# Per-chunk transpose and modulation step of a fused gated-convolution mixer kernel

A Trainium2 kernel in raw Bass for eight cores, reviewed for correctness before it was run.

## The reference

~~~python
import jax, jax.numpy as jnp
from jax import lax
import numpy as np
D_MODEL = 1024
BATCH = 8
SEQ = 8192
DEPTH = 1
DEC_BATCH = 32
DEC_SEQ = 2048
PAST_LEN = 128
MIX_WIDTH = D_MODEL
W_A = MIX_WIDTH // 2
W_B = MIX_WIDTH - W_A
HEAD_DIM = 64
N_HEADS_A = W_A // HEAD_DIM
N_HEADS_B = W_B // HEAD_DIM
CONV_A = 3
CONV_B = 31
RMS_EPS = 1e-6
LN_EPS = 1e-5
IN_COLS = 4 * W_A + 3 * W_B
SPLITS = (W_A, 2 * W_A, 3 * W_A, 4 * W_A, 4 * W_A + W_B, 4 * W_A + 2 * W_B)
kernel_name = "hybrid_gated_conv_conformer_encoder"
def rmsnorm(x, g):
    xf = x.astype(jnp.float32)
    y = xf * lax.rsqrt(jnp.mean(xf * xf, axis=-1, keepdims=True) + RMS_EPS)
    return (y * g.astype(jnp.float32)).astype(x.dtype)
def dwconv(x, w):
    k = w.shape[0]
    pad = k // 2
    return lax.conv_general_dilated(
        x, w[:, None, :].astype(x.dtype), window_strides=(1,), padding=[(pad, pad)],
        dimension_numbers=("NWC", "WIO", "NWC"), feature_group_count=x.shape[-1])
def head_layernorm(x, g, b):
    bsz, L, _ = x.shape
    xf = x.astype(jnp.float32).reshape(bsz, L, N_HEADS_B, HEAD_DIM)
    mu = jnp.mean(xf, axis=-1, keepdims=True)
    var = jnp.mean(jnp.square(xf - mu), axis=-1, keepdims=True)
    y = ((xf - mu) * lax.rsqrt(var + LN_EPS)).reshape(bsz, L, W_B)
    return (y * g.astype(jnp.float32) + b.astype(jnp.float32)).astype(x.dtype)
def mixer_layer(x, c, norm_g, w_ada, b_ada, w_in, conv_a_w, conv_b_w, conv_b_b, ln_g, ln_b, w_out):
    mod = jax.nn.silu(c) @ w_ada + b_ada
    shift, scale, gate = jnp.split(mod, 3, axis=-1)
    h = rmsnorm(x, norm_g) * (1.0 + scale[:, None, :]) + shift[:, None, :]
    p = h @ w_in
    a_in, a_b, a_c, a_z, b_v, b_g, b_z = jnp.split(p, SPLITS, axis=-1)
    y_a = a_b * dwconv(a_c * a_in, conv_a_w) * jax.nn.silu(a_z)
    u = b_v * jax.nn.sigmoid(b_g)
    u = dwconv(u, conv_b_w) + conv_b_b
    y_b = jax.nn.silu(head_layernorm(u, ln_g, ln_b)) * jax.nn.silu(b_z)
    y = jnp.concatenate([y_a, y_b], axis=-1) @ w_out
    return x + gate[:, None, :] * y
def run_trunk(x, c, norm_g, w_ada, b_ada, w_in, conv_a_w, conv_b_w, conv_b_b, ln_g, ln_b, w_out, final_g):
    for l in range(DEPTH):
        x = mixer_layer(x, c, norm_g[l], w_ada[l], b_ada[l], w_in[l], conv_a_w[l],
                        conv_b_w[l], conv_b_b[l], ln_g[l], ln_b[l], w_out[l])
    return rmsnorm(x, final_g)
def setup_inputs(seed: int = 0) -> dict:
    key = jax.random.key(seed)
    ks = jax.random.split(key, 16)
    f32 = jnp.float32
    D = D_MODEL
    x_prompt = jax.random.normal(ks[0], (BATCH, SEQ, D), f32)
    x_sample = jax.random.normal(ks[1], (DEC_BATCH, DEC_SEQ, D), f32)
    c_prompt = jax.random.normal(ks[2], (BATCH, D), f32)
    c_sample = jax.random.normal(ks[3], (DEC_BATCH, D), f32)
    norm_g = 1.0 + 0.02 * jax.random.normal(ks[4], (DEPTH, D), f32)
    w_ada = jax.random.normal(ks[5], (DEPTH, D, 3 * D), f32) * (D ** -0.5)
    b_ada = 0.02 * jax.random.normal(ks[6], (DEPTH, 3 * D), f32)
    w_in = jax.random.normal(ks[7], (DEPTH, D, IN_COLS), f32) * (D ** -0.5)
    conv_a_w = jax.random.normal(ks[8], (DEPTH, CONV_A, W_A), f32) * (CONV_A ** -0.5)
    conv_b_w = jax.random.normal(ks[9], (DEPTH, CONV_B, W_B), f32) * (CONV_B ** -0.5)
    conv_b_b = 0.02 * jax.random.normal(ks[10], (DEPTH, W_B), f32)
    ln_g = 1.0 + 0.02 * jax.random.normal(ks[11], (DEPTH, W_B), f32)
    ln_b = 0.02 * jax.random.normal(ks[12], (DEPTH, W_B), f32)
    w_out = jax.random.normal(ks[13], (DEPTH, MIX_WIDTH, D), f32) * (MIX_WIDTH ** -0.5)
    final_g = 1.0 + 0.02 * jax.random.normal(ks[14], (D,), f32)
    return {"x_prompt": x_prompt, "x_sample": x_sample, "c_prompt": c_prompt, "c_sample": c_sample,
            "norm_g": norm_g, "w_ada": w_ada, "b_ada": b_ada, "w_in": w_in,
            "conv_a_w": conv_a_w, "conv_b_w": conv_b_w, "conv_b_b": conv_b_b,
            "ln_g": ln_g, "ln_b": ln_b, "w_out": w_out, "final_g": final_g}
def reference(x_prompt, x_sample, c_prompt, c_sample, norm_g, w_ada, b_ada, w_in,
              conv_a_w, conv_b_w, conv_b_b, ln_g, ln_b, w_out, final_g):
    y_prompt = run_trunk(x_prompt, c_prompt, norm_g, w_ada, b_ada, w_in, conv_a_w,
                         conv_b_w, conv_b_b, ln_g, ln_b, w_out, final_g)
    y_sample = run_trunk(x_sample, c_sample, norm_g, w_ada, b_ada, w_in, conv_a_w,
                         conv_b_w, conv_b_b, ln_g, ln_b, w_out, final_g)
    return (y_prompt, y_sample)
~~~

## The kernel before

This version read memory that it had not written, or went out of bounds:

~~~text
RuntimeError: Attempt to read data for psum tensor pb7 (id: 8) accessed memory that's partially uninitialized
~~~

~~~python
import contextlib
import numpy as np
import concourse.bass as bass
import concourse.mybir as mybir
from concourse.bass_utils import run_bass_kernel_spmd
F32 = mybir.dt.float32
BF16 = mybir.dt.bfloat16
AF = mybir.ActivationFunctionType
ALU = mybir.AluOpType
D = 1024
NT = 512
WA_ = 512
INC = 3584
KB = 31
KA = 3
NQ = 8
UW = NT + 32
XW = NT + 4 * (NQ - 1)
RMS_EPS = 1e-6
LN_EPS = 1e-5
N_CORES = 8
SEQ_TILES = (16, 4, 4, 4, 4)
class Tracker:
    ENGINES = ("tensor", "vector", "scalar", "gpsimd", "sync")
    def __init__(self, nc, stack):
        self.nc = nc
        self.stack = stack
        self.sems = {}
        self.count = {}
        self.streams = {e: [] for e in self.ENGINES}
        self.waited = {e: {} for e in self.ENGINES}
        self.lastw = {}
        self.readers = {}
        self.pending = {e: [] for e in self.ENGINES}
        self.nsem = 0
        self.clock = 0
        self.touch = {}
        for e in ("tensor", "vector", "scalar", "gpsimd"):
            self._sem(e)
    def _sem(self, key):
        if key not in self.sems:
            self.nsem += 1
            self.sems[key] = self.stack.enter_context(self.nc.semaphore("sm%d" % self.nsem))
            self.count[key] = 0
        return self.sems[key]
    def _need(self, eng, evs):
        need = {}
        for ev in evs:
            if ev is None:
                continue
            k, v = ev
            if v > need.get(k, 0):
                need[k] = v
        for k, v in need.items():
            if self.waited[eng].get(k, 0) >= v:
                continue
            self.waited[eng][k] = v
            sem = self.sems[k]
            self.streams[eng].append(lambda e, sem=sem, v=v: e.wait_ge(sem, v))
    def _deps(self, eng, reads, writes):
        evs = []
        for b in reads:
            evs.append(self.lastw.get(b))
        for b in writes:
            evs.append(self.lastw.get(b))
            evs.extend(self.readers.get(b, ()))
        return evs
    def _touch(self, reads, writes):
        self.clock += 1
        for b in reads:
            self.touch[b] = self.clock
        for b in writes:
            self.touch[b] = self.clock
    def op(self, eng, fn, reads=(), writes=(), signal=True):
        self._touch(reads, writes)
        self._need(eng, self._deps(eng, reads, writes))
        self.pending[eng].append((tuple(reads), tuple(writes)))
        if signal:
            self.count[eng] += 1
            v = self.count[eng]
            sem = self.sems[eng]
            self.streams[eng].append(lambda e, fn=fn, sem=sem: fn(e).then_inc(sem, 1))
            ev = (eng, v)
            for rs, ws in self.pending[eng]:
                for b in rs:
                    self.readers.setdefault(b, []).append(ev)
                for b in ws:
                    self.lastw[b] = ev
                    self.readers[b] = []
            self.pending[eng] = []
        else:
            self.streams[eng].append(lambda e, fn=fn: fn(e))
    def dma(self, eng, fn, reads=(), writes=(), semkey=None):
        self._touch(reads, writes)
        self._sem(semkey)
        self._need(eng, self._deps(eng, reads, writes))
        self.count[semkey] += 16
        v = self.count[semkey]
        sem = self.sems[semkey]
        self.streams[eng].append(lambda e, fn=fn, sem=sem: fn(e).then_inc(sem, 16))
        ev = (semkey, v)
        for b in reads:
            self.readers.setdefault(b, []).append(ev)
        for b in writes:
            self.lastw[b] = ev
            self.readers[b] = []
        return ev
    def emit(self):
        with self.nc.Block() as block:
            for name in self.ENGINES:
                stream = self.streams[name]
                if not stream:
                    continue
                def body(e, stream=stream):
                    for f in stream:
                        f(e)
                getattr(block, name)(body)
class Ring:
    def __init__(self, name, bufs, tracker):
        self.name, self.bufs, self.t = name, bufs, tracker
        self.pinned = set()
    def next(self, pin=False):
        cands = [j for j in range(len(self.bufs)) if j not in self.pinned]
        j = min(cands, key=lambda j: self.t.touch.get((self.name, j), -1 + 0.001 * j))
        self.t.clock += 1
        self.t.touch[(self.name, j)] = self.t.clock
        if pin:
            self.pinned.add(j)
        return self.bufs[j], (self.name, j)
    def unpin(self, key):
        self.pinned.discard(key[1])
def build_nc(seq_tiles=SEQ_TILES):
    nseq = len(seq_tiles)
    ntiles = sum(seq_tiles)
    tile_seq, tile_first, tile_last = [], [], []
    for s, n in enumerate(seq_tiles):
        for t in range(n):
            tile_seq.append(s)
            tile_first.append(t == 0)
            tile_last.append(t == n - 1)
    nc = bass.Bass("TRN2", target_bir_lowering=False)
    x_d = nc.dram_tensor("x", [ntiles * NT, D], F32, kind="ExternalInput").ap()
    cT_d = nc.dram_tensor("cT", [D, nseq], F32, kind="ExternalInput").ap()
    ng_d = nc.dram_tensor("ngT", [128, 8], F32, kind="ExternalInput").ap()
    wada_d = nc.dram_tensor("w_ada", [D, 3 * D], F32, kind="ExternalInput").ap()
    bada_d = nc.dram_tensor("b_ada", [1, 3 * D], F32, kind="ExternalInput").ap()
    win_d = nc.dram_tensor("w_in", [D, INC], F32, kind="ExternalInput").ap()
    ca_d = nc.dram_tensor("caT", [128, 4 * KA], F32, kind="ExternalInput").ap()
    wsel_d = nc.dram_tensor("wsel", [128, 4 * 4 * NQ], F32, kind="ExternalInput").ap()
    cbb_d = nc.dram_tensor("cbbT", [128, 4], F32, kind="ExternalInput").ap()
    lng_d = nc.dram_tensor("lngT", [128, 4], F32, kind="ExternalInput").ap()
    lnb_d = nc.dram_tensor("lnbT", [128, 4], F32, kind="ExternalInput").ap()
    wout_d = nc.dram_tensor("w_out", [D, D], F32, kind="ExternalInput").ap()
    fg_d = nc.dram_tensor("fg", [1, D], F32, kind="ExternalInput").ap()
    y_d = nc.dram_tensor("y", [ntiles * NT, D], F32, kind="ExternalOutput").ap()
    gate_d = nc.dram_tensor("gate_scratch", [nseq, D], F32).ap()
    with contextlib.ExitStack() as st:
        def sb(name, shape, dt):
            return st.enter_context(nc.sbuf_tensor(name, shape, dt))
        def ps(name, shape, dt):
            return st.enter_context(nc.psum_tensor(name, shape, dt))
        T = Tracker(nc, st)
        w_in_sb = sb("w_in_sb", [128, 8, INC], BF16)
        w_out_sb = sb("w_out_sb", [128, 8, D], BF16)
        WC = sb("WC", [128, 4, 4, NQ, 32], BF16)
        dg = sb("dg", [128, 32], F32)
        wsel = sb("wsel_sb", [128, 4, 4, NQ], F32)
        Bm = sb("Bm", [128, 128], BF16)
        Bn = sb("Bn", [128, 128], BF16)
        ident = sb("ident", [128, 128], BF16)
        identf = sb("identf", [128, 128], F32)
        Cm = sb("Cm", [128, 128], F32)
        ones = sb("ones", [128, 8], F32)
        mhalf = sb("mhalf", [128, 4], F32)
        cT_sb = sb("cT_sb", [128, 8, nseq], F32)
        thc = sb("thc", [128, 8, nseq], F32)
        scT = sb("scT", [128, 8, nseq], F32)
        ngT = sb("ngT_sb", [128, 8], F32)
        caT = sb("caT_sb", [128, 4 * KA], F32)
        cbb = sb("cbb_sb", [128, 4], F32)
        lng = sb("lng_sb", [128, 4], F32)
        lnb = sb("lnb_sb", [128, 4], F32)
        cbs = sb("cbs", [128, 4], F32)
        gsT = sb("gsT", [128, 8, nseq], F32)
        shT = sb("shT", [128, 8, nseq], F32)
        fg_bc = sb("fg_bc", [128, D], F32)
        gate_bc = sb("gate_bc", [128, D], F32)
        xs = sb("xs", [128, 4, D], BF16)
        dmy = sb("dmy", [128, 2], F32)
        hT = sb("hT", [128, 8, NT], BF16)
        yT2 = [sb("yT%d" % i, [128, 8, NT], BF16) for i in range(2)]
        u_sb = [sb("u%d" % i, [128, 4, UW], BF16) for i in range(2)]
        X = sb("X", [128, 4, 4, XW], BF16)
        t1_sb = [sb("t1%d" % i, [128, 4, NT + 2], BF16) for i in range(2)]
        ga = sb("ga", [128, 4, NT], BF16)
        gb2 = [sb("gb%d" % i, [128, 4, NT], BF16) for i in range(2)]
        sqr = Ring("sq", [sb("sq%d" % i, [128, NT], BF16) for i in range(4)], T)
        ssA = sb("ssA", [128, 4], F32)
        msA = sb("msA", [128, 4], F32)
        rsA = sb("rsA", [128, 4], F32)
        ssE = sb("ssE", [128, 8], F32)
        msE = sb("msE", [128, 8], F32)
        rsE = sb("rsE", [128, 8], F32)
        XB = Ring("xb", [sb("xb%d" % i, [128, D], F32) for i in range(6)], T)
        TP = Ring("tp", [sb("tp%d" % i, [128, NT], F32) for i in range(5)], T)
        PB = Ring("pb", [ps("pb%d" % i, [128, NT], F32) for i in range(8)], T)
        cur = {"eidx": 0}
        def mk_ident(t, key):
            T.op("gpsimd", lambda e: e.memset(t[:], 0.0), writes=[key])
            T.op("gpsimd", lambda e: e.affine_select(out=t[:], in_=t[:], compare_op=ALU.not_equal, fill=1.0,
                                                     base=0, pattern=[[-1, 128]], channel_multiplier=1),
                 reads=[key], writes=[key])
        wcnt = {"n": 0}
        def load_w_block(kind, blk):
            for kc in range(8):
                load_w_piece(kind, blk, kc)
        def load_w_piece(kind, blk, kc):
            if True:
                stg, skey = TP.next()
                if kind == "in":
                    src = win_d[kc * 128:(kc + 1) * 128, blk * NT:(blk + 1) * NT]
                    dst = w_in_sb[:, kc, blk * NT:(blk + 1) * NT]
                    wkey = ("w_in", blk)
                else:
                    src = wout_d[kc * 128:(kc + 1) * 128, blk * NT:(blk + 1) * NT]
                    dst = w_out_sb[:, kc, blk * NT:(blk + 1) * NT]
                    wkey = ("w_out", blk)
                T.dma("sync", lambda e, stg=stg, src=src: e.dma_start(out=stg[:], in_=src), writes=[skey], semkey=("tpl", skey[1]))
                wcnt["n"] += 1
                if wcnt["n"] % 2 == 0:
                    T.op("vector", lambda e, stg=stg, dst=dst: e.tensor_copy(out=dst, in_=stg[:]), reads=[skey], writes=[wkey])
                else:
                    T.op("scalar", lambda e, stg=stg, dst=dst: e.activation(out=dst, in_=stg[:], func=AF.Copy), reads=[skey], writes=[wkey])
        mk_ident(ident, "ident")
        mk_ident(identf, "identf")
        def mk_block(t, key, val, diag=None):
            T.op("gpsimd", lambda e: e.memset(t[:], val), writes=[key])
            T.op("gpsimd", lambda e: e.affine_select(out=t[:, 0:64], in_=t[:, 0:64], compare_op=ALU.is_ge, fill=0.0,
                                                     base=63, pattern=[[0, 64]], channel_multiplier=-1),
                 reads=[key], writes=[key])
            T.op("gpsimd", lambda e: e.affine_select(out=t[:, 64:128], in_=t[:, 64:128], compare_op=ALU.is_ge, fill=0.0,
                                                     base=-64, pattern=[[0, 64]], channel_multiplier=1),
                 reads=[key], writes=[key])
            if diag is not None:
                T.op("gpsimd", lambda e: e.affine_select(out=t[:], in_=t[:], compare_op=ALU.not_equal, fill=diag,
                                                         base=0, pattern=[[-1, 128]], channel_multiplier=1),
                     reads=[key], writes=[key])
        mk_block(Cm, "Cm", -1.0 / 64, diag=63.0 / 64)
        mk_block(Bm, "Bm", 1.0 / 64)
        mk_block(Bn, "Bn", -1.0 / 64)
        T.op("gpsimd", lambda e: e.memset(dg[:], 0.0), writes=["dg"])
        for k4 in range(4):
            T.op("gpsimd", lambda e, k4=k4: e.affine_select(out=dg[:], in_=dg[:], compare_op=ALU.not_equal, fill=0.5,
                                                            base=-32 * k4, pattern=[[-1, 32]], channel_multiplier=1),
                 reads=["dg"], writes=["dg"])
        for i_ in range(2):
            T.op("gpsimd", lambda e, i_=i_: e.memset(u_sb[i_][:], 0.0), writes=[("u", i_)])
        T.op("gpsimd", lambda e: e.memset(ones[:], 1.0), writes=["ones"])
        T.op("gpsimd", lambda e: e.memset(mhalf[:], -0.5), writes=["mhalf"])
        small = [(cT_sb, cT_d.rearrange("(k p) s -> p k s", p=128), "cT"), (ngT, ng_d, "ngT"), (caT, ca_d, "caT"),
                 (wsel, wsel_d.rearrange("p (j g q) -> p j g q", j=4, g=4), "wsel"), (cbb, cbb_d, "cbb"), (lng, lng_d, "lng"), (lnb, lnb_d, "lnb")]
        for t, d, key in small:
            T.dma("sync", lambda e, t=t, d=d: e.dma_start(out=t[:], in_=d), writes=[key], semkey=("ld", key))
        bstage = [(fg_bc, "fg_bc"), (gate_bc, "gate_bc"), (gate_bc, "gate_bc")]
        def load_bias(third):
            t, key = bstage[third]
            T.dma("sync", lambda e: e.dma_start(out=t[0:1, :], in_=bada_d[0:1, third * D:(third + 1) * D]),
                  writes=[key], semkey=("ldb", third))
        load_bias(0)
        load_bias(1)
        T.op("scalar", lambda e: e.activation(out=thc[:], in_=cT_sb[:], func=AF.Tanh, scale=0.5), reads=["cT"], writes=["thc"])
        T.op("vector", lambda e: e.scalar_tensor_tensor(out=scT[:], in0=thc[:], scalar=1.0, in1=cT_sb[:], op0=ALU.add, op1=ALU.mult),
             reads=["thc", "cT"], writes=["scT"])
        T.op("vector", lambda e: e.tensor_scalar(out=scT[:], in0=scT[:], scalar1=0.5, scalar2=None, op0=ALU.mult),
             reads=["scT"], writes=["scT"])
        def a_load(i):
            row0 = i * NT
            for sub in range(4):
                xbuf, xkey = XB.next(pin=True)
                T.dma("sync", lambda e, xbuf=xbuf, r=row0 + sub * 128: e.dma_start(out=xbuf[:], in_=x_d[r:r + 128, :]),
                      writes=[xkey], semkey=("xl", xkey[1]))
                a_prep.bufs[sub] = (xbuf, xkey)
        def a_square(i, sub):
            xbuf, xkey = a_prep.bufs[sub]
            T.op("scalar", lambda e: e.activation(out=xs[:, sub, :], in_=xbuf[:], func=AF.Square, accum_out=ssA[:, sub:sub + 1]),
                 reads=[xkey], writes=[("xs", sub), "ssA"])
        def a_scale(i):
            T.op("vector", lambda e: e.tensor_scalar(out=msA[:], in0=ssA[:], scalar1=1.0 / D, scalar2=RMS_EPS, op0=ALU.mult, op1=ALU.add),
                 reads=["ssA"], writes=["msA"])
            T.op("gpsimd", lambda e: e.tensor_tensor(out=rsA[:], in0=msA[:], in1=mhalf[:], op=ALU.pow), reads=["msA", "mhalf"], writes=["rsA"])
            for sub in range(4):
                xbuf, xkey = a_prep.bufs[sub]
                T.op("gpsimd", lambda e, xbuf=xbuf, sub=sub: e.tensor_scalar(out=xs[:, sub, :], in0=xbuf[:], scalar1=rsA[:, sub:sub + 1],
                                                                             scalar2=1.0, op0=ALU.mult, op1=ALU.mult),
                     reads=[xkey, "rsA"], writes=[("xs", sub)])
                XB.unpin(xkey)
        def a_prep(i):
            a_load(i)
            for sub in range(4):
                a_square(i, sub)
            a_scale(i)
        a_prep.bufs = [None] * 4
        def mod_thirds(thirds, between):
            banks = {}
            for third in thirds:
                banks[third] = [PB.next(pin=True), PB.next(pin=True)]
            for kc in range(8):
                for third in thirds:
                    xbuf, xkey = XB.next()
                    T.dma("sync", lambda e, xbuf=xbuf, kc=kc, third=third: e.dma_start(
                        out=xbuf[:], in_=wada_d[kc * 128:(kc + 1) * 128, third * D:(third + 1) * D]),
                        writes=[xkey], semkey=("xl", xkey[1]))
                    for h in range(2):
                        bank, bkey = banks[third][h]
                        T.op("tensor", lambda e, bank=bank, xbuf=xbuf, kc=kc, h=h: e.matmul(
                            bank[0:nseq, :], lhsT=scT[:, kc, :], rhs=xbuf[:, h * NT:(h + 1) * NT], start=(kc == 0), stop=False),
                            reads=["scT", xkey], writes=[bkey], signal=(h == 1))
                    between()
            out = {}
            for third in thirds:
                t, key = bstage[third]
                for h in range(2):
                    bank, bkey = banks[third][h]
                    T.op("tensor", lambda e, bank=bank, t=t, h=h: e.matmul(
                        bank[0:nseq, :], lhsT=ones[0:1, 0:nseq], rhs=t[0:1, h * NT:(h + 1) * NT], start=False, stop=True),
                        reads=["ones", key], writes=[bkey])
            for third in thirds:
                mbuf, mkey = XB.next()
                for h in range(2):
                    bank, bkey = banks[third][h]
                    T.op("vector", lambda e, mbuf=mbuf, bank=bank, h=h: e.tensor_copy(
                        out=mbuf[0:nseq, h * NT:(h + 1) * NT], in_=bank[0:nseq, :]), reads=[bkey], writes=[mkey])
                    PB.unpin(bkey)
                out[third] = (mbuf, mkey)
            return out
        first_pieces = [("in", blk, kc) for blk in (5, 4, 0, 2) for kc in range(8)]
        def between():
            for _ in range(2):
                if first_pieces:
                    load_w_piece(*first_pieces.pop(0))
        a_prep(0)
        mb = mod_thirds([0, 1], between)
        while first_pieces:
            load_w_piece(*first_pieces.pop(0))
        modbuf = [mb[0], mb[1], None]
        T.dma("sync", lambda e: e.dma_start(out=fg_bc[:], in_=fg_d.partition_broadcast(128)), writes=["fg_bc"], semkey="ld_fg")
        def gate_part():
            load_bias(2)
            g = mod_thirds([2], lambda: None)[2]
            T.dma("sync", lambda e: e.dma_start(out=gate_d, in_=g[0][0:nseq, :]), reads=[g[1]], writes=["gate_d"], semkey="st_gate")
            load_gate(0)
        bank_sh, bkey_sh = PB.next()
        bank_sc, bkey_sc = PB.next()
        for kc in range(8):
            T.op("tensor", lambda e, kc=kc: e.transpose(out=bank_sh[:, kc * nseq:(kc + 1) * nseq],
                                                        in_=modbuf[0][0][0:nseq, kc * 128:(kc + 1) * 128],
                                                        identity=identf[0:nseq, 0:nseq]),
                 reads=[modbuf[0][1], "identf"], writes=[bkey_sh], signal=(kc == 7))
        for kc in range(8):
            T.op("tensor", lambda e, kc=kc: e.transpose(out=bank_sc[:, kc * nseq:(kc + 1) * nseq],
                                                        in_=modbuf[1][0][0:nseq, kc * 128:(kc + 1) * 128],
                                                        identity=identf[0:nseq, 0:nseq]),
                 reads=[modbuf[1][1], "identf"], writes=[bkey_sc], signal=(kc == 7))
        T.op("vector", lambda e: e.tensor_copy(out=shT[:].rearrange("p k s -> p (k s)"), in_=bank_sh[:, 0:8 * nseq]),
             reads=[bkey_sh], writes=["shT"])
        for kc in range(8):
            T.op("vector", lambda e, kc=kc: e.tensor_scalar(out=gsT[:, kc, :], in0=bank_sc[:, kc * nseq:(kc + 1) * nseq],
                                                            scalar1=1.0, scalar2=ngT[:, kc:kc + 1], op0=ALU.add, op1=ALU.mult),
                 reads=[bkey_sc, "ngT"], writes=["gsT"])
        bank_cb, bkey_cb = PB.next()
        T.op("tensor", lambda e: e.matmul(bank_cb[:, 0:4], lhsT=Cm[:], rhs=cbb[:], start=True, stop=True),
             reads=["Cm", "cbb"], writes=[bkey_cb])
        T.op("vector", lambda e: e.tensor_copy(out=cbs[:], in_=bank_cb[:, 0:4]), reads=[bkey_cb], writes=["cbs"])
        def build_conv_w():
            for j in range(4):
                T.op("vector" if j % 2 == 0 else "gpsimd", lambda e, j=j: e.tensor_tensor(
                    out=WC[:, j].rearrange("p g q c -> p (g q) c"),
                    in0=wsel[:, j].rearrange("p g q -> p (g q)").unsqueeze(2).to_broadcast([128, 4 * NQ, 32]),
                    in1=dg[:].unsqueeze(1).to_broadcast([128, 4 * NQ, 32]), op=ALU.mult),
                     reads=["dg", "wsel"], writes=[("WC", j)])
        def load_gate(s):
            T.dma("sync", lambda e: e.dma_start(out=gate_bc[:], in_=gate_d[s:s + 1, :].partition_broadcast(128)),
                  reads=["gate_d"], writes=["gate_bc"], semkey="ld_gate")
        def a_T(i):
            for kc in range(8):
                a_T_group(i, kc)
        def a_T_group(i, kc):
            s = tile_seq[i]
            bk, pkey = PB.next()
            pt = bk[:].bitcast(BF16)[:, 0:NT]
            for sub in range(4):
                T.op("tensor", lambda e, sub=sub: e.transpose(out=pt[:, sub * 128:(sub + 1) * 128],
                                                              in_=xs[:, sub, kc * 128:(kc + 1) * 128], identity=ident[:]),
                     reads=[("xs", sub), "ident"], writes=[pkey], signal=(sub == 3))
                T.op("vector", lambda e: e.tensor_scalar(out=hT[:, kc, :], in0=pt, scalar1=gsT[:, kc, s:s + 1],
                                                     scalar2=shT[:, kc, s:s + 1], op0=ALU.mult, op1=ALU.add),
                 reads=[pkey, "gsT", "shT"], writes=[("hT", kc)])
        hT_keys = [("hT", kc) for kc in range(8)]
        def mm1(col0):
            bank, bkey = PB.next()
            for kc in range(8):
                T.op("tensor", lambda e, bank=bank, kc=kc: e.matmul(bank[:], lhsT=w_in_sb[:, kc, col0:col0 + 128], rhs=hT[:, kc, :],
                                                                    start=(kc == 0), stop=(kc == 7)),
                     reads=[("w_in", col0 // NT), ("hT", kc)], writes=[bkey], signal=(kc == 7))
            return bank, bkey
        def glu(i, j):
            u = u_sb[i % 2]
            bank, bkey = mm1(2560 + j * 128)
            th, tkey = TP.next()
            T.op("scalar", lambda e: e.activation(out=th[:], in_=bank[:], func=AF.Tanh, scale=0.5), reads=[bkey], writes=[tkey])
            bank2, bkey2 = mm1(2048 + j * 128)
            T.op("vector", lambda e: e.scalar_tensor_tensor(out=u[:, j, 15:15 + NT], in0=th[:], scalar=1.0, in1=bank2[:],
                                                            op0=ALU.add, op1=ALU.mult),
                 reads=[tkey, bkey2], writes=[("u", i % 2)])
        def halo(i, bufs, name, n):
            cur_, prv = bufs[i % 2], bufs[1 - i % 2]
            ck, pk = (name, i % 2), (name, 1 - i % 2)
            if tile_first[i]:
                T.op("gpsimd", lambda e: e.memset(cur_[:, :, 0:n], 0.0), writes=[ck])
            else:
                T.op("gpsimd", lambda e: e.tensor_copy(out=prv[:, :, NT + n:NT + 2 * n], in_=cur_[:, :, n:2 * n]), reads=[ck], writes=[pk])
                T.op("gpsimd", lambda e: e.tensor_copy(out=cur_[:, :, 0:n], in_=prv[:, :, NT:NT + n]), reads=[pk], writes=[ck])
            if tile_last[i]:
                T.op("gpsimd", lambda e: e.memset(cur_[:, :, NT + n:NT + 2 * n], 0.0), writes=[ck])
        def t1_group(i, j):
            t1 = t1_sb[i % 2]
            bank, bkey = mm1(j * 128)
            ain, akey = TP.next()
            T.op("scalar", lambda e: e.activation(out=ain[:], in_=bank[:], func=AF.Copy), reads=[bkey], writes=[akey])
            bank2, bkey2 = mm1(1024 + j * 128)
            T.op("vector", lambda e: e.tensor_tensor(out=t1[:, j, 1:1 + NT], in0=bank2[:], in1=ain[:], op=ALU.mult),
                 reads=[akey, bkey2], writes=[("t1", i % 2)])
        def b2_a(j):
            bank, bkey = mm1(1536 + j * 128)
            th, tkey = TP.next()
            T.op("scalar", lambda e, th=th, bank=bank: e.activation(out=th[:], in_=bank[:], func=AF.Silu), reads=[bkey], writes=[tkey])
            bank2, bkey2 = mm1(512 + j * 128)
            T.op("vector", lambda e, th=th, bank2=bank2, j=j: e.tensor_tensor(out=ga[:, j, :], in0=bank2[:], in1=th[:], op=ALU.mult),
                 reads=[tkey, bkey2], writes=[("ga", j)])
        def b2_b(i, j):
            gb = gb2[i % 2]
            bank, bkey = mm1(3072 + j * 128)
            T.op("scalar", lambda e: e.activation(out=gb[:, j, :], in_=bank[:], func=AF.Silu), reads=[bkey], writes=[("gb", i % 2, j)])
        def conv_a(i, j):
            slot = i % 2
            t1 = t1_sb[slot]
            acc, akey = TP.next()
            T.op("vector", lambda e: e.tensor_scalar(out=acc[:], in0=t1[:, j, 0:NT], scalar1=caT[:, j * KA:j * KA + 1], scalar2=None, op0=ALU.mult),
                 reads=[("t1", slot), "caT"], writes=[akey])
            for k in (1, 2):
                T.op("vector", lambda e, k=k: e.scalar_tensor_tensor(out=acc[:], in0=t1[:, j, k:k + NT], scalar=caT[:, j * KA + k:j * KA + k + 1],
                                                                   in1=acc[:], op0=ALU.mult, op1=ALU.add),
                     reads=[("t1", slot), "caT", akey], writes=[akey])
            T.op("vector", lambda e: e.tensor_tensor(out=yT2[slot][:, j, :], in0=acc[:], in1=ga[:, j, :], op=ALU.mult),
                 reads=[akey, ("ga", j)], writes=[("yT", slot, j)])
        def x_fill(i):
            slot = i % 2
            u = u_sb[slot]
            for g in range(4):
                for k4 in range(4):
                    T.dma("sync", lambda e, g=g, k4=k4: e.dma_start(out=X[32 * k4:32 * k4 + 32, :, g, :],
                                                                    in_=u[32 * g:32 * g + 32, :, k4:k4 + XW]),
                          reads=[("u", slot)], writes=[("X", g, k4)], semkey="xfill")
        xkeys = [("X", g, k4) for g in range(4) for k4 in range(4)]
        def conv_b(j):
            bank, bkey = PB.next(pin=True)
            for q in range(NQ):
                for g in range(4):
                    T.op("tensor", lambda e, q=q, g=g: e.matmul(
                        bank[32 * g:32 * g + 32, :], lhsT=WC[:, j, g, q, :], rhs=X[:, j, g, 4 * q:4 * q + NT],
                        start=(q == 0), stop=(q == NQ - 1), tile_position=(0, 32 * g)),
                        reads=[("WC", j)] + xkeys, writes=[bkey], signal=(q == NQ - 1 and g == 3))
            zb, zkey = sqr.next(pin=True)
            T.op("scalar", lambda e: e.activation(out=zb[:], in_=bank[:], func=AF.Copy), reads=[bkey], writes=[zkey])
            return {"j": j, "bank": bank, "bkey": bkey, "zb": zb, "zkey": zkey}
        def ln_center(c):
            bank, zb = c["bank"], c["zb"]
            T.op("tensor", lambda e: e.matmul(bank[:], lhsT=Bn[:], rhs=zb[:], start=False, stop=True, skip_group_check=True),
                 reads=["Bn", c["zkey"]], writes=[c["bkey"]])
            T.op("scalar", lambda e: e.activation(out=zb[:], in_=bank[:], func=AF.Square, bias=cbs[:, c["j"]:c["j"] + 1], scale=1.0),
                 reads=[c["bkey"], "cbs"], writes=[c["zkey"]])
        def ln_var(c):
            zb = c["zb"]
            vb, vkey = PB.next(pin=True)
            T.op("tensor", lambda e: e.matmul(vb[:], lhsT=Bm[:], rhs=zb[:], start=True, stop=True), reads=["Bm", c["zkey"]], writes=[vkey])
            c["vb"], c["vkey"] = vb, vkey
            sqr.unpin(c["zkey"])
        def ln_rstd(c):
            vb, bank, j = c["vb"], c["bank"], c["j"]
            r, rkey = TP.next()
            T.op("scalar", lambda e: e.activation(out=r[:], in_=vb[:], func=AF.Ln, bias=LN_EPS, scale=1.0), reads=[c["vkey"]], writes=[rkey])
            PB.unpin(c["vkey"])
            T.op("scalar", lambda e: e.activation(out=r[:], in_=r[:], func=AF.Exp, scale=-0.5), reads=[rkey], writes=[rkey])
            T.op("vector", lambda e: e.scalar_tensor_tensor(out=bank[:], in0=bank[:], scalar=cbs[:, j:j + 1], in1=r[:], op0=ALU.add, op1=ALU.mult),
                 reads=[rkey, "cbs"], writes=[c["bkey"]])
        def ln_out(ti, c):
            bank, j = c["bank"], c["j"]
            gb, yT = gb2[ti % 2], yT2[ti % 2]
            r, rkey = TP.next()
            T.op("scalar", lambda e: e.activation(out=r[:], in_=bank[:], func=AF.Silu, scale=lng[:, j:j + 1], bias=lnb[:, j:j + 1]),
                 reads=[c["bkey"], "lng", "lnb"], writes=[rkey])
            PB.unpin(c["bkey"])
            T.op("gpsimd", lambda e: e.tensor_tensor(out=yT[:, 4 + j, :], in0=r[:], in1=gb[:, j, :], op=ALU.mult),
                 reads=[rkey, ("gb", ti % 2, j)], writes=[("yT", ti % 2, 4 + j)])
        def table_of(func, col):
            T.op("scalar", lambda e: e.activation(out=dmy[:, col:col + 1], in_=ones[:, 0:1], func=func), reads=["ones"], writes=["dmy%d" % col])
        def d_loads(i):
            row0 = i * NT
            for sub in range(4):
                xbuf, xkey = XB.next(pin=True)
                T.dma("sync", lambda e, xbuf=xbuf, r=row0 + sub * 128: e.dma_start(out=xbuf[:], in_=x_d[r:r + 128, :]),
                      writes=[xkey], semkey=("xl", xkey[1]))
                d_loads.bufs[sub] = (xbuf, xkey)
        d_loads.bufs = [None] * 4
        def stage_d(i, hooks):
            yT = yT2[i % 2]
            row0 = i * NT
            fin = []
            for sub in range(4):
                xbuf, xkey = d_loads.bufs[sub]
                for h in range(2):
                    bank, bkey = PB.next()
                    for kc in range(8):
                        T.op("tensor", lambda e, bank=bank, kc=kc, sub=sub, h=h: e.matmul(
                            bank[:], lhsT=yT[:, kc, sub * 128:(sub + 1) * 128], rhs=w_out_sb[:, kc, h * NT:(h + 1) * NT],
                            start=(kc == 0), stop=(kc == 7)),
                            reads=[("yT", i % 2, kc), ("w_out", h)], writes=[bkey], signal=(kc == 7))
                    tmp, tkey = TP.next()
                    T.op("vector", lambda e, tmp=tmp, bank=bank, h=h: e.tensor_tensor(out=tmp[:], in0=bank[:], in1=gate_bc[:, h * NT:(h + 1) * NT], op=ALU.mult),
                         reads=[bkey, "gate_bc"], writes=[tkey])
                    T.op("gpsimd", lambda e, tmp=tmp, xbuf=xbuf, h=h: e.tensor_tensor(out=xbuf[:, h * NT:(h + 1) * NT], in0=tmp[:],
                                                                                      in1=xbuf[:, h * NT:(h + 1) * NT], op=ALU.add),
                         reads=[tkey, xkey], writes=[xkey])
                    hooks.get(sub * 2 + h, lambda: None)()
                fin.append((xbuf, xkey, row0 + sub * 128))
                if len(fin) > 1:
                    d_finish(*fin.pop(0))
            while fin:
                d_finish(*fin.pop(0))
        def d_finish(xbuf, xkey, r):
            c = cur["eidx"] % 8
            cur["eidx"] += 1
            jb, jkey = TP.next()
            T.op("scalar", lambda e: e.activation(out=jb[:].bitcast(BF16), in_=xbuf[:], func=AF.Square, accum_out=ssE[:, c:c + 1]),
                 reads=[xkey], writes=[jkey, ("ssE", c)])
            T.op("vector", lambda e: e.tensor_scalar(out=msE[:, c:c + 1], in0=ssE[:, c:c + 1], scalar1=1.0 / D, scalar2=RMS_EPS,
                                                     op0=ALU.mult, op1=ALU.add), reads=[("ssE", c)], writes=[("msE", c)])
            T.op("gpsimd", lambda e: e.tensor_tensor(out=rsE[:, c:c + 1], in0=msE[:, c:c + 1], in1=mhalf[:, 0:1], op=ALU.pow),
                 reads=[("msE", c), "mhalf"], writes=[("rsE", c)])
            T.op("vector", lambda e: e.scalar_tensor_tensor(out=xbuf[:], in0=xbuf[:], scalar=rsE[:, c:c + 1], in1=fg_bc[:],
                                                            op0=ALU.mult, op1=ALU.mult),
                 reads=[xkey, ("rsE", c), "fg_bc"], writes=[xkey])
            T.dma("sync", lambda e: e.dma_start(out=y_d[r:r + 128, :], in_=xbuf[:]),
                  reads=[xkey], writes=[("ydram", xkey[1])], semkey=("xst", xkey[1]))
            XB.unpin(xkey)
        def conv_phase(k, nxt):
            tg = [] if nxt is None else list(range(8))
            def tr(n):
                for _ in range(n):
                    if tg:
                        a_T_group(nxt, tg.pop(0))
            if k is None:
                tr(8)
                return {}, None
            tr(2)
            c0 = conv_b(0)
            tr(2)
            c1 = conv_b(1)
            ln_center(c0)
            table_of(AF.Ln, 0)
            tr(2)
            c2 = conv_b(2)
            ln_center(c1)
            ln_var(c0)
            tr(2)
            c3 = conv_b(3)
            ln_rstd(c0)
            ln_center(c2)
            ln_var(c1)
            def h0():
                ln_rstd(c1)
                ln_center(c3)
                ln_var(c2)
            def h1():
                ln_rstd(c2)
                ln_var(c3)
            def h2():
                ln_rstd(c3)
                table_of(AF.Silu, 1)
            return {0: h0, 1: h1, 2: h2}, (k, [c0, c1, c2, c3])
        a_T(0)
        left = None
        for i in range(ntiles + 2):
            cur_ok = i < ntiles
            if i + 1 < ntiles:
                a_load(i + 1)
            for j in range(4):
                if cur_ok:
                    glu(i, j)
                if left is not None:
                    ln_out(left[0], left[1][j])
            left = None
            if cur_ok:
                halo(i, u_sb, "u", 15)
            if 1 <= i <= ntiles:
                x_fill(i - 1)
            if i == 0:
                build_conv_w()
                for blk in (6, 3, 1):
                    load_w_block("in", blk)
                load_w_block("out", 0)
                load_w_block("out", 1)
            if cur_ok:
                for j in range(4):
                    t1_group(i, j)
                    if i + 1 < ntiles:
                        a_square(i + 1, j)
                if i + 1 < ntiles:
                    a_scale(i + 1)
                halo(i, t1_sb, "t1", 1)
            if i >= 2:
                if tile_first[i - 2] and tile_seq[i - 2] > 0:
                    load_gate(tile_seq[i - 2])
                d_loads(i - 2)
            for j in range(4):
                if cur_ok:
                    b2_b(i, j)
                if j < 2 and 1 <= i <= ntiles:
                    conv_a(i - 1, j)
            for j in range(4):
                if cur_ok:
                    b2_a(j)
                if j < 2 and 1 <= i <= ntiles:
                    conv_a(i - 1, 2 + j)
            hooks, left = conv_phase(i - 1 if 1 <= i <= ntiles else None, i + 1 if i + 1 < ntiles else None)
            if i == 0:
                gate_part()
            if i >= 2:
                stage_d(i - 2, hooks)
            else:
                for k in sorted(hooks):
                    hooks[k]()
        T._need("sync", [(k, v) for k, v in T.count.items() if isinstance(k, tuple) and k[0] == "xst"])
        T.emit()
    return nc
def _core_inputs(k, x_prompt, x_sample, c_prompt, c_sample, shared):
    xs4 = x_sample[4 * k:4 * k + 4].reshape(-1, D)
    x = np.concatenate([x_prompt[k], xs4], axis=0)
    cT = np.ascontiguousarray(np.concatenate([c_prompt[k][None], c_sample[4 * k:4 * k + 4]], axis=0).T)
    m = {"x": np.ascontiguousarray(x, dtype=np.float32), "cT": cT.astype(np.float32)}
    m.update(shared)
    return m
def _wsel(w):
    out = np.zeros((4, 32, 4, 4, NQ), np.float32)
    wk = w.reshape(KB, 4, 4, 32)
    for q in range(NQ):
        for k4 in range(4):
            if 4 * q + k4 < KB:
                out[k4, :, :, :, q] = wk[4 * q + k4].transpose(2, 0, 1)
    return np.ascontiguousarray(out.reshape(128, 4 * 4 * NQ))
def _shared(norm_g, w_ada, b_ada, w_in, conv_a_w, conv_b_w, conv_b_b, ln_g, ln_b, w_out, final_g):
    f = lambda a: np.ascontiguousarray(np.asarray(a, dtype=np.float32))
    return {
        "ngT": f(np.asarray(norm_g)[0].reshape(8, 128).T),
        "w_ada": f(np.asarray(w_ada)[0]),
        "b_ada": f(np.asarray(b_ada)[0].reshape(1, 3 * D)),
        "w_in": f(np.asarray(w_in)[0]),
        "caT": f(np.asarray(conv_a_w)[0].reshape(KA, 4, 128).transpose(2, 1, 0).reshape(128, 4 * KA)),
        "wsel": _wsel(np.asarray(conv_b_w, dtype=np.float32)[0]),
        "cbbT": f(np.asarray(conv_b_b)[0].reshape(4, 128).T),
        "lngT": f(np.asarray(ln_g)[0].reshape(4, 128).T),
        "lnbT": f(np.asarray(ln_b)[0].reshape(4, 128).T),
        "w_out": f(np.asarray(w_out)[0]),
        "fg": f(np.asarray(final_g).reshape(1, D)),
    }
def kernel(x_prompt, x_sample, c_prompt, c_sample, norm_g, w_ada, b_ada, w_in,
           conv_a_w, conv_b_w, conv_b_b, ln_g, ln_b, w_out, final_g):
    x_prompt = np.asarray(x_prompt, dtype=np.float32)
    x_sample = np.asarray(x_sample, dtype=np.float32)
    c_prompt = np.asarray(c_prompt, dtype=np.float32)
    c_sample = np.asarray(c_sample, dtype=np.float32)
    shared = _shared(norm_g, w_ada, b_ada, w_in, conv_a_w, conv_b_w, conv_b_b, ln_g, ln_b, w_out, final_g)
    nc = build_nc(SEQ_TILES)
    in_maps = [_core_inputs(k, x_prompt, x_sample, c_prompt, c_sample, shared) for k in range(N_CORES)]
    res = run_bass_kernel_spmd(nc, in_maps, core_ids=list(range(N_CORES)))
    y_prompt = np.empty_like(x_prompt)
    y_sample = np.empty_like(x_sample)
    for k in range(N_CORES):
        y = res.results[k]["y"]
        y_prompt[k] = y[:8192]
        y_sample[4 * k:4 * k + 4] = y[8192:].reshape(4, 2048, D)
    return (y_prompt, y_sample)
~~~

## The change

The helper `a_T_group` transposes one 128-channel chunk of the normalised input for four 128-row sub-blocks into one PSUM bank. It then applies the adaptive scale and shift while evacuating the bank into `hT`. The edit runs that evacuation once per chunk, after all four transposes, so that the vector engine reads 512 columns that are all written. The rest of the kernel pipelines projections, two depthwise convolutions, a head layernorm and the output projection over 32 tiles per core, with semaphores generated by the `Tracker` class.

~~~diff
--- before.py
+++ after.py
@@ -391,9 +391,9 @@
             for sub in range(4):
                 T.op("tensor", lambda e, sub=sub: e.transpose(out=pt[:, sub * 128:(sub + 1) * 128],
                                                               in_=xs[:, sub, kc * 128:(kc + 1) * 128], identity=ident[:]),
                      reads=[("xs", sub), "ident"], writes=[pkey], signal=(sub == 3))
-                T.op("vector", lambda e: e.tensor_scalar(out=hT[:, kc, :], in0=pt, scalar1=gsT[:, kc, s:s + 1],
+            T.op("vector", lambda e: e.tensor_scalar(out=hT[:, kc, :], in0=pt, scalar1=gsT[:, kc, s:s + 1],
                                                      scalar2=shT[:, kc, s:s + 1], op0=ALU.mult, op1=ALU.add),
                  reads=[pkey, "gsT", "shT"], writes=[("hT", kc)])
         hT_keys = [("hT", kc) for kc in range(8)]
         def mm1(col0):
~~~

## The check

The check is the build for the chip, then a run in the instruction-level simulator with its race detector on. The run must end, and the outputs must be finite and agree with the reference within bounds. The ways it can end:

A. it passes
B. a data race: two accesses to the same memory (SBUF, PSUM or DRAM) that nothing orders, a PSUM bank conflict among them
C. a semaphore race: a wait that different increments can meet, or an increment or clear that is not ordered with a wait and can change what the wait sees
D. deadlock or hang: instructions wait on each other for ever, whether the build finds the cycle, the simulator stops, or the run times out
E. NaN or inf turns up in an output or on the way
F. wrong values: finite, but they differ from the reference by more than the check allows
G. a read of memory that was never written or still holds another tile's data, or an access out of bounds
H. the build refuses the kernel: no space, an operand or instruction that the hardware rules do not allow, or a check of the builder such as low-precision accumulation
I. the chip stops the program with an error

## The review, before the run

**The changed lines.** Four transposes fill `pt[:, 0:512]`, and `signal=(sub == 3)` publishes one tensor event for the whole group. The vector op now follows the loop and waits on that event through `reads=[pkey, ...]`. The old read came after `sub == 0`, with 384 columns unwritten and no event published. `pt`, `kc` and `s` are locals of one call, so the late-run lambdas bind correctly. `hT` has one buffer, but every `mm1` of tile i is traced before `conv_phase` transposes tile i+1, so the `("hT", kc)` readers order the overwrite.

**Tracker.** Every wait names an event of an op earlier in one global order, and each engine runs in order, so no cycle is possible. Unsignalled ops publish with the next signalled op on their engine, and no other engine's op falls between. `("w_in", blk)` keeps only its last writer, but each piece waits for the previous one, so the last event covers all eight.

**Rings.**
- PB: `c0..c3` stay pinned until `ln_out` in the next iteration, plus at most one variance bank. That is 5 of 8, leaving 3 for `stage_d`.
- XB: `a_load` pins 4 of 6. `a_scale` releases them before `d_loads` pins 4, and `d_finish` releases those before the next `a_load`.
- `sqr`: at most 4 of 4 are needed, and `ln_var` unpins.
- TP buffers are unpinned, but each is consumed before its ring is asked again.

**Shared semaphore `xfill`.** Sixteen copies per tile add 256. `conv_b` reads all `xkeys` and waits for 256·n, which only the full set can meet. The next batch also waits on small values such as 16. In `x_fill(1)` the gpsimd wait comes first: `halo(2)` follows `glu(2)`, which waited for 256, so those increments are already ordered. When a tile is first in its sequence, that halo does not write the previous slot. There the order comes from the preceding `stage_d` stores, whose matmuls follow `conv_b` on the tensor queue. New fills wait for `conv_b`'s tensor event.

**PSUM accumulation.** `conv_b` opens four groups in one bank, one per 32-partition output. The Trainium skill's PSUM page says a start clears only the bank's written quadrants, so the groups are independent. `ln_center` uses `start=False` on columns whose bits all four groups set, after the scalar copy of the bank. This region deserves the least trust, because it depends on quadrant-wise bits and an explicit `skip_group_check=True`.

**Indices.** X reads `4*q` up to 28+512 = 540 = `XW`. Fill reads `u` up to 3+540 = 543, within 544. Tap 31 has zero weight and meets only finite `u`, because both slots are cleared first. The offset of 15 matches the padding, and `dg`'s 0.5 cancels the doubled `(tanh+1)*b_v`. The right halo 527..541 is filled by `halo(i+1)` or zeroed before `x_fill(i)`. The t1 halo works the same way.

**Buffers across tiles.** `conv_a(i-1, 0/1)` precedes `b2_a(0/1)`, and `conv_a(i-1, 2/3)` precedes `b2_a(2/3)`, so the single `ga` is safe. `ln_out(i-2)` reads `gb2[i%2]` before `b2_b(i)` rewrites it. `gate_bc` reloads come after the previous tile's `stage_d`.

**Numerics.** `cbs` centres the conv bias, so the centred value plus `cbs` equals the reference's. The variance averages squares and is non-negative before `Ln` with eps. In the projections and `conv_b`, operands are bf16 with fp32 sums, and the residual stays fp32.

**Operands.** No vector op takes two PSUM tensors, and gpsimd touches none. The earlier version already built and reached simulation, and no operand shape changed. Code after the first transpose, including `Silu`, was not demonstrated by that run.

A 0.77, B 0.04, C 0.04, D 0.03, E 0.01, F 0.05, G 0.04, H 0.01, I 0.01.

Forecast: A

## The result

The version passed the check.

## Why

**The changed evacuation.** The only difference between the two versions is the indentation of one `T.op("vector", ...)` in `a_T_group`. The version before stopped with "Attempt to read data for psum tensor pb7 (id: 8) accessed memory that's partially uninitialized", and this one passes, so that placement decided the outcome.

The bank name can be counted. `mod_thirds([0, 1], between)` takes pb0 to pb3, `bank_sh` and `bank_sc` take pb4 and pb5, and `bank_cb` takes pb6. The first `a_T_group` call of `a_T(0)` therefore gets pb7, never used before.

Inside the loop, the first pass of the vector op read all 512 columns of `pt` when only `sub == 0` had been issued. It also had no event of that transpose to wait for, because `signal=(sub == 3)` leaves the earlier transposes in `pending`, and on this first use of pb7 `lastw[pkey]` is empty. After the loop, the fourth transpose has published one event for the group, and `reads=[pkey, "gsT", "shT"]` turns it into a wait. The four 128-column slices fill exactly the `[:, 0:NT]` that is read. Signalling at `sub == 0` instead would leave three slices outside that wait (not run).

**The shared `xfill` semaphore.** Sixteen copies of +16 make 256 per tile. `conv_b` reads all `xkeys`, so it waits for the full 256·n. The next batch waits for smaller values, such as `X`'s last writer, which partial increments could meet if the earlier copies were still in flight. Two paths close this:
- When `halo` copies into the previous slot, the fill's first wait is on that gpsimd event. The copy follows `glu`, whose vector write to the current slot waited for every reader of that slot, among them the copies of the batch before.
- Otherwise the preceding `stage_d` stores sit earlier on the sync queue. They depend on matmuls issued after `conv_b` on the tensor queue.

Without either path, a small wait could be met by other copies' increments (not run).

**Accumulation in `conv_b` and `ln_center`.** Four groups are open in one bank, one per 32-partition output, each with `start=(q == 0)`. The Trainium skill's PSUM page says a start clears the written bits only in the quadrants the matmul writes, so the groups do not disturb one another. `ln_center` adds with `start=False` to columns that all four groups have written. It waits for the scalar copy through `zb` and the bank's readers. `start=True` there would overwrite the convolution (not run).

**Pinned rings.** `conv_phase` holds `c0` to `c3` and at most one variance bank, because `ln_rstd` unpins one before the next `ln_var` pins. That leaves three banks for `stage_d`. XB holds four of six at a time, since `a_scale` unpins before `d_loads` pins.

**Single buffers.** `conv_a(i - 1, j)` is traced before `b2_a(j)` rewrites `ga` for each `j`. `hT` is rewritten in `conv_phase`, after every `mm1` of the current tile, and its readers are tracked per `kc`.

**What the evidence does not settle.** No run with a part left out isolates the `xfill` ordering, the pins or the accumulation. The pass fits the argument for each without testing it separately. The error text does not say which pass of the old loop made the reported read.

## On a chip

The simulator pass leaves open how the ScalarE results of `Silu`, `Tanh`, `Ln` and `Exp` compare on silicon. Nothing shown gives a chip run or a timing.

## The review in hindsight

The deciding step was right: "The vector op now follows the loop and waits on that event through `reads=[pkey, ...]`", together with "384 columns unwritten and no event published" for the old place. It found both halves of the old fault, the missing data and the missing order.

The review also worked through `xfill`, the one semaphore that many transfers in flight together share, instead of trusting the tracker there. One case is missing. It covers the trips where "a tile is first in its sequence", but with 32 tiles the trip `i = 32` runs `x_fill(31)` with no current tile, so no `glu` or `halo` runs. The same `stage_d` argument closes it: `stage_d(29)` at `i = 31` follows `conv_phase` for tile 30.

Its bound for `sqr` is loose. `ln_var(c0)` unpins before `conv_b(3)` pins, so three buffers are held at most, not four. Neither point affects the forecast.

## What to carry to other kernels

When several writes fill one PSUM bank and only the last one signals, check that the reader is traced after that last write; the indentation of one call is enough to move it inside the loop. Compare the columns read with the columns written at that point, and look up which event the dependency tracker holds then. Where several DMAs share one semaphore, a wait below the full count says little by itself, so find what else orders the earlier transfers, including on the last trips of the loop.
